# A change to a kernel

A Trainium2 kernel in Tile. Each change is traced through the code before it is run; then its result is given, and at the end why.

## The inputs

From the reference program:

~~~python
D_MODEL = 1024
BATCH = 1
SEQ = 2048
DEPTH = 1
EXPAND = 2
D_MIX = EXPAND * D_MODEL
GROUP_W = D_MIX // 2
RET_HEADS = 8
RET_HEAD_DIM = GROUP_W // RET_HEADS
CHUNK = 128
ROPE_THETA = 10000.0
POOL_WINDOWS = (2, 4, 8, 16)
N_POOL = len(POOL_WINDOWS)
POOL_C = GROUP_W // N_POOL
N_PROJ = 6
EPS = 1e-6
kernel_name = "hybrid_retention_pool_parallel_heads"
_drawn_inputs = setup_inputs
def setup_inputs(seed: int = 0) -> dict:
    key = jax.random.key(seed)
    ks = jax.random.split(key, 10)
    x = jax.random.normal(ks[0], (BATCH, SEQ, D_MODEL), jnp.float32)
    offs = jax.random.randint(ks[1], (BATCH, 1), 0, 1024, dtype=jnp.int32)
    positions = (offs + jnp.arange(SEQ, dtype=jnp.int32)[None, :]).astype(jnp.int32)
    w_in = jax.random.normal(ks[2], (DEPTH, D_MODEL, N_PROJ * GROUP_W), jnp.float32) * D_MODEL ** -0.5
    w_out = jax.random.normal(ks[3], (DEPTH, D_MIX, D_MODEL), jnp.float32) * D_MIX ** -0.5
    pool_w = jax.random.normal(ks[4], (DEPTH, N_POOL, POOL_C, POOL_C), jnp.float32) * POOL_C ** -0.5
    pool_scale = 1.0 + 0.1 * jax.random.normal(ks[5], (DEPTH, GROUP_W), jnp.float32)
    ret_norm_g = 1.0 + 0.02 * jax.random.normal(ks[6], (DEPTH, GROUP_W), jnp.float32)
    pre_norm_g = 1.0 + 0.02 * jax.random.normal(ks[7], (DEPTH, D_MODEL), jnp.float32)
    post_norm_g = 1.0 + 0.02 * jax.random.normal(ks[8], (DEPTH, D_MODEL), jnp.float32)
    return {"x": x, "positions": positions, "w_in": w_in, "w_out": w_out,
            "pool_w": pool_w, "pool_scale": pool_scale, "ret_norm_g": ret_norm_g,
            "pre_norm_g": pre_norm_g, "post_norm_g": post_norm_g}
def setup_inputs(seed=0):
    import zlib
    import numpy as np
    out = dict(_drawn_inputs(seed))
    spreads = {}
    factors = {}
    for name, (base, spread) in spreads.items():
        noise = np.random.default_rng([zlib.crc32(name.encode()), seed]).standard_normal(out[name].shape)
        drawn = base * np.exp(spread * noise) if base else spread * noise
        out[name] = __import__('jax').numpy.asarray(drawn.astype(out[name].dtype))
    for name, factor in factors.items():
        out[name] = (out[name] * factor).astype(out[name].dtype)
    return out
~~~

## The kernel

This version passes the check below. Parts that the changes do not touch are left out, as marked.

~~~python
import math
from contextlib import ExitStack
import numpy as np
import concourse.bass as bass
import concourse.tile as tile
from concourse import mybir
from concourse._compat import with_exitstack
F32 = mybir.dt.float32
F32R = mybir.dt.float32r
I32 = mybir.dt.int32
AF = mybir.ActivationFunctionType
ALU = mybir.AluOpType
P = 128
SEQ = 2048
DM = 1024
KT = DM // P
KH = KT // 2
BLK = 512
NBLK = SEQ // BLK
CPB = BLK // P
HEADS = 8
HD = 128
FT = 16
# ... lines 24 to 26 left out
HIST = 16
MAGIC = 12582912.0
RSQRT_SEED = 1597463007.0
PI_SAFE = 3.1415925
GAMMAS = [1.0 - 2.0 ** (-5.0 - h) for h in range(HEADS)]
C_ID, C_TRI, C_G2, C_EPS, C_CNT, C_INVF, C_SGN, C_HPI = 0, 128, 256, 264, 272, 336, 337, 338
C_W = 339
def _two_pi_parts():
    rest = 2.0 * math.pi
    parts = []
    for _ in range(3):
        m, e = math.frexp(rest)
        part = math.ldexp(math.floor(m * 256.0), e - 8)
        parts.append(part)
        rest -= part
    parts.append(float(np.float32(rest)))
    return parts
def _constants():
# ... lines 45 to 53 left out
    half = HD // 2
    expo = -(np.arange(half, dtype=np.float32) / np.float32(half))
    c[:, C_INVF] = np.tile(10000.0 ** expo.astype(np.float64), 2)
    c[:, C_SGN] = np.where(idx < half, -1.0, 1.0)
    c[:, C_HPI] = math.pi / 2.0
# ... lines 59 to 62 left out
def layer_kernel(ctx: ExitStack, tc: tile.TileContext, x, xt, pos, wt, wut, wo, pw, cols, postg, const, out):
    nc = tc.nc
    kp = ctx.enter_context(tc.tile_pool(name="kp", bufs=1))
    res = ctx.enter_context(tc.tile_pool(name="res", bufs=1))
    wp = ctx.enter_context(tc.tile_pool(name="wp", bufs=1))
    tmp = ctx.enter_context(tc.tile_pool(name="tmp", bufs=1))
    sml = ctx.enter_context(tc.tile_pool(name="sml", bufs=3))
    ps = ctx.enter_context(tc.tile_pool(name="ps", bufs=1, space=bass.MemoryType.PSUM))
    dr = ctx.enter_context(tc.tile_pool(name="dr", bufs=1, space=bass.MemoryType.DRAM))
    warm = kp.tile([P, 1], F32, name="warm")
    nc.vector.memset(warm, 0.0)
    nc.scalar.activation(out=warm, in_=warm, func=AF.Silu)
    cst = kp.tile([P, C_W], F32, name="cst")
    col = kp.tile([P, 3 * KT], F32, name="col")
    ones = kp.tile([P, P], F32, name="ones")
# ... lines 78 to 84 stand in the diff
    tabd = {b: dr.tile([P, 2, BLK], F32, name=f"tabd{b}", tag=f"tabd{b}") for b in (2, 3)}
    state = [kp.tile([P, HD], F32, name=f"state{h}", tag=f"state{h}") for h in range(HEADS)]
    hist = [kp.tile([P, HIST], F32, name=f"hist{f}", tag=f"hist{f}") for f in range(KT)]
    def X(name):
        return wp.tile([P, BLK], F32, name=name, tag="x", bufs=NX)
    def XH(name):
        return wp.tile([P, BLK], F32, name=name, tag="xh", bufs=NXH)
    def T(name):
        return tmp.tile([P, BLK + HIST], F32, name=name, tag="t", bufs=NT)
    def acc(name):
        return ps.tile([P, BLK], F32, name=name, tag="acc", bufs=4)
    def rps(name):
        return ps.tile([P, BLK], F32, name=name, tag="rt", bufs=4)
    def r32(ap):
        return ap.bitcast(F32R)
    def rsqrt(v, n, name):
        y = sml.tile([P, n], F32, name=f"y_{name}", tag=f"rsy{n}")
        t = sml.tile([P, n], F32, name=f"t_{name}", tag=f"rst{n}")
        nc.vector.tensor_scalar(out=y.bitcast(I32), in0=v.bitcast(I32), scalar1=-0.5, scalar2=RSQRT_SEED,
                                op0=ALU.mult, op1=ALU.add)
        for _ in range(3):
            nc.vector.scalar_tensor_tensor(out=t, in0=y, scalar=-0.5, in1=v, op0=ALU.mult, op1=ALU.mult)
            nc.vector.tensor_tensor(out=t, in0=t, in1=y, op=ALU.mult)
            nc.vector.scalar_tensor_tensor(out=y, in0=t, scalar=1.5, in1=y, op0=ALU.add, op1=ALU.mult)
        return y
    def split(hi, lo, val, eng=None):
        nc.scalar.copy(out=r32(hi), in_=val)
        (eng or nc.vector).tensor_tensor(out=r32(lo), in0=val, in1=hi, op=ALU.subtract)
    slots = []
    def slot():
        if slots:
            for stage in slots.pop(0):
                stage()
    def later(i, stage):
        while len(slots) <= i:
            slots.append([])
        slots[i].append(stage)
    class Resident:
        def __init__(self, n):
            self.n, self.raw, self.hi, self.lo = n, {}, {}, {}
        def tile(self, name):
            return res.tile([P, DM], F32, name=f"{name}_{self.n}", tag="rl", bufs=15)
        def pair(self, name):
            return [self.tile(f"{name}_{q}") for q in range(2)]
# ... lines 129 to 158 stand in the diff
                hi = res.tile([P, DM], F32, name=f"rh{p}{q}_{self.n}", tag="rh", bufs=14)
                lo = self.tile(f"rl{p}{q}")
                split(hi, lo, val[q], eng)
                self.hi[p].append(hi)
                self.lo[p].append(lo)
        def fetch(self, p, src):
            val = self.pair(f"m{p}")
            for q in range(2):
                view = src[q]
                dst = val[q] if len(view.shape) == 2 else val[q].rearrange("p (f c) -> p f c", f=2)
                nc.sync.dma_start(out=dst, in_=view)
            self.split(p, val)
    def load_h(r, b0, b1):
        b11 = r.pair("b11")
        b12 = [X(f"b12_{r.n}_{j}") for j in range(KH)]
        for q in range(2):
            nc.sync.dma_start(out=b11[q], in_=xt[b0, q])
            for j in range(2):
                nc.sync.dma_start(out=b12[2 * q + j], in_=xt[b1, q][:, j * BLK:(j + 1) * BLK])
        b22, b21 = r.pair("b22"), r.pair("b21")
        for q in range(2):
            nc.sync.dma_start(out=b22[q], in_=xt[b1, 2 + q])
# ... lines 181 to 199 stand in the diff
        src = {p: made[n, p] for p in range(1, 8) if (n, p) in made}
        if n >= 2:
            f0 = (n - 2) * KT
            src[1] = [o_view(f0, q, 0) for q in range(2)]
            src[2] = [o_view(f0 + KH, q, 0) for q in range(2)]
            src[3] = [o_view(f0 + KH, q, BLK) for q in range(2)]
        return src
    def combine_tile(n, j, b11, b12, b21, b22, keep):
        s = slice((j % 2) * BLK, (j % 2 + 1) * BLK)
        def put(p, t):
            nc.gpsimd.dma_start(out=made[n, p][j // 2][:, s], in_=t)
        def op(p, a, b, alu):
            t = T(f"c{n}{p}{j}")[:, :BLK]
            nc.vector.tensor_tensor(out=t, in0=a, in1=b, op=alu)
            put(p, t)
            return t
        if keep:
            for p, t in ((1, b11), (2, b21), (3, b22)):
                put(p, t)
        t1 = op(5, b11, b12, ALU.subtract)
        t2 = op(6, b22, t1, ALU.add)
# ... lines 221 to 230 left out
        combine_tile(1, j, t["b11"], t["b12"], t["b21"], t["b22"], True)
    def combine_o(n, j):
        f0, t = (n - 2) * KT, {}
        for name, f, c0 in (("b11", f0 + j, 0), ("b12", f0 + j, BLK), ("b22", f0 + KH + j, BLK),
                            ("b21", f0 + KH + j, 0)):
            t[name] = T(f"{name}_{n}{j}")[:, :BLK]
            nc.sync.dma_start(out=t[name], in_=wo[f, :, c0:c0 + BLK])
        combine_tile(n, j, t["b11"], t["b12"], t["b21"], t["b22"], False)
    class Unit:
# ... lines 240 to 243 left out
        def load(self):
            self.raw = {}
            def land(name, q):
                t, view = X(f"{name}_{self.name}"), self.quads[q]
                dst = t if len(view.shape) == 2 else t.rearrange("p (f t) -> p f t", f=KH)
                nc.sync.dma_start(out=dst, in_=view)
                self.raw[name] = t
                return dst
            s1 = land("S1", "21")
            s3 = land("S3", "11")
            nc.gpsimd.dma_start(out=s1, in_=self.quads["22"], accum_op=ALU.add)
            nc.gpsimd.dma_start(out=s3, in_=self.quads["21"], accum_op=ALU.add)
            for q in ("11", "12", "22"):
                land(q, q)
        def add(self, k, a, b, eng):
            t = X(f"s{k}_{self.name}")
            eng.tensor_tensor(out=t, in0=a, in1=b, op=ALU.add)
            self.raw[k] = t
        def split(self, p, k, eng=None):
            hi, lo = XH(f"h{p}_{self.name}"), X(f"l{p}_{self.name}")
            split(hi, lo, self.raw.pop(k), eng)
            self.op[p] = (hi, lo)
        def prep(self, i):
            raw = self.raw
            if i == 0:
                self.add("S2", raw["S1"], raw["11"], nc.vector)
            elif i == 1:
                self.split(1, "11")
            elif i == 2:
                self.add("S4", raw["S2"], raw["12"], nc.vector)
                self.split(6, "S2")
            elif i == 3:
                self.split(2, "12")
            elif i == 4:
                self.split(5, "S1")
            elif i == 5:
                self.split(7, "S3")
            elif i == 7:
                self.split(4, "22")
            elif i == 8:
                self.split(3, "S4")
        def product(self, p, r):
# ... lines 286 to 289 left out
            whi, wlo = self.op.pop(p)
# ... lines 291 to 317 left out
            elif p == 7:
                def c22(dst):
                    nc.vector.tensor_tensor(out=dst, in0=o, in1=self.x5, op=ALU.subtract)
# ... lines 321 to 323 left out
            elif p == 3:
                def c12(dst):
                    nc.vector.tensor_tensor(out=dst, in0=o, in1=self.u2, op=ALU.subtract)
                self.uses["12"](c12, False)
    def landed(c, in_psum, name):
        if in_psum:
            t = T(name)[:, :BLK]
            nc.scalar.copy(out=t, in_=c)
            return t
        t = T(name)[:, :BLK]
        c(t)
        return t
    def stats_rows(b, tiles):
        ss = sml.tile([P, 2 * CPB], F32, name=f"ss{b}", tag="ss", bufs=4)
        for st in range(CPB):
            for j in range(2):
                r = tiles(st, j)
# ... lines 341 to 379 stand in the diff
        nc.vector.tensor_tensor(out=v, in0=s2[:, :, 0], in1=s2[:, :, 1], op=ALU.add)
        return v
    def scale_h(b, ss, n=CPB):
        v = sml.tile([P, n], F32, name=f"ms{b}", tag=f"ms{n}")
        nc.vector.tensor_scalar(out=v, in0=ss, scalar1=1.0 / DM, scalar2=EPS, op0=ALU.mult, op1=ALU.add)
        return rsqrt(v, n, f"h{b}")
    def diagonals(b, rs):
        dg = T(f"dg{b}")
        dg3 = dg[:, :BLK].rearrange("p (s t) -> p s t", s=CPB)
        nc.vector.tensor_tensor(out=dg3, in0=ident.unsqueeze(1).broadcast_to([P, CPB, P]),
                                in1=rs.unsqueeze(2).broadcast_to([P, CPB, P]), op=ALU.mult)
        return dg
    rb = {}
    def spread_h(b, dg, keep):
        o = rps(f"rb{b}")
        nc.tensor.matmul(o, ones, dg[:, :BLK], start=True, stop=True)
        rb[b] = o
        if keep:
            rb[b] = T(f"rb{b}")[:, :BLK]
            nc.vector.tensor_copy(out=rb[b], in_=o)
    tabs = {}
    def table_tiles(b):
        tabs[b] = [tmp.tile([P, BLK], F32, name=f"{n}{b}", tag=n, bufs=2) for n in ("cos", "sin")]
        return tabs[b]
    def tables(b):
# ... lines 405 to 427 stand in the diff
    def rope(c, in_psum, b, name):
        o = T(f"rot_{name}")[:, :BLK]
        if in_psum:
            p = c
        else:
            c(o)
            p = o
        sw = T(f"sw_{name}")[:, :BLK]
        nc.scalar.copy(out=sw[0:64, :], in_=p[64:128, :])
        nc.scalar.copy(out=sw[64:128, :], in_=p[0:64, :])
        nc.vector.tensor_tensor(out=o, in0=p, in1=tabs[b][0], op=ALU.mult)
        nc.gpsimd.tensor_tensor(out=sw, in0=sw, in1=tabs[b][1], op=ALU.mult)
# ... lines 440 to 445 stand in the diff
            self.gam = GAMMAS[h] ** P
        def scores(self):
            n = self.n
            tp = rps(f"kt{n}")
            for c in chunks:
                nc.tensor.transpose(out=tp[:, c], in_=self.k[:, c], identity=ident)
            sp = rps(f"sp{n}")
            for c in chunks:
                nc.tensor.matmul(sp[:, c], self.k[:, c], self.q[:, c], start=True, stop=True)
            self.kn = T(f"kn{n}")[:, :BLK]
            nc.scalar.copy(out=self.kn, in_=tp)
            self.sT = T(f"sT{n}")[:, :BLK]
            nc.vector.scalar_tensor_tensor(out=self.sT.rearrange("p (c t) -> p c t", c=CPB),
                                           in0=sp.rearrange("p (c t) -> p c t", c=CPB),
                                           scalar=1.0 / self.gam, in1=tri4, op0=ALU.mult, op1=ALU.mult)
        def values(self):
            tp = rps(f"vt{self.n}")
            for c in chunks:
                nc.tensor.transpose(out=tp[:, c], in_=self.vT[:, c], identity=ident)
            self.v = T(f"vn{self.n}")[:, :BLK]
# ... lines 466 to 483 left out
        def outputs(self):
            n, b, h = self.n, self.b, self.h
            op = rps(f"op{n}")
            for i, c in enumerate(chunks):
                first = b == 0 and i == 0
# ... lines 489 to 491 left out
            if self.last is not None:
                nc.vector.scalar_tensor_tensor(out=state[h], in0=self.r[CPB - 1], scalar=self.gam, in1=self.last,
                                               op0=ALU.mult, op1=ALU.add)
            bst = sml.tile([P, CPB, 6], F32, name=f"bst{n}", tag="bst")
            mv = sml.tile([P, CPB, 2], F32, name=f"mv{n}", tag="mv")
            for i, c in enumerate(chunks):
                nc.vector.bn_stats(out=bst[:, i, :], in_=op[:, c])
                nc.vector.bn_aggr(out=mv[:, i, :], in_=bst[:, i, :])
            var = sml.tile([P, CPB], F32, name=f"var{n}", tag="var")
            nc.vector.tensor_scalar(out=var, in0=mv[:, :, 1], scalar1=cst[:, C_EPS + h:C_EPS + h + 1],
                                    scalar2=None, op0=ALU.add)
            rs = rsqrt(var, CPB, f"o{n}")
            self.on = T(f"on{n}")[:, :BLK]
            shift = sml.tile([P, CPB], F32, name=f"sh{n}", tag="sh")
            nc.vector.scalar_tensor_tensor(out=shift, in0=mv[:, :, 0], scalar=-1.0, in1=rs,
                                           op0=ALU.mult, op1=ALU.mult)
            for i, c in enumerate(chunks):
                nc.scalar.activation(out=self.on[:, c], in_=op[:, c], func=AF.Identity, scale=rs[:, i:i + 1],
                                     bias=shift[:, i:i + 1])
        def gated(self):
            tp = rps(f"ot{self.n}")
            for c in chunks:
# ... lines 514 to 520 stand in the diff
    def head_units(h, b0, b1):
        p0, p1 = Head(h, b0), Head(h, b1)
        def q0(c, i):
            p0.q = rope(c, i, b0, f"q{p0.n}")
        def q1(c, i):
            p1.q = rope(c, i, b1, f"q{p1.n}")
        def k0(c, i):
            p0.k = rope(c, i, b0, f"k{p0.n}")
        def k1(c, i):
            p1.k = rope(c, i, b1, f"k{p1.n}")
        def q1_last(c, i):
            q1(c, i)
            later(1, p0.scores)
            later(3, p1.scores)
        def silu(p, c, i):
            p.sg = T(f"sg{p.n}")[:, :BLK]
            if not i:
                c(p.sg)
                c = p.sg
            nc.scalar.activation(out=p.sg, in_=c, func=AF.Silu)
# ... lines 541 to 559 left out
    def pool_unit(f, b0, b1):
        g = f // 2
        win, E = WINDOWS[g], BLK + HIST
        sg, ub = {}, {}
        def gate(b):
            def use(c, i):
                t = T(f"gp{f}_{b}")[:, :BLK]
                if not i:
                    c(t)
                    c = t
                nc.scalar.activation(out=t, in_=c, func=AF.Silu)
                sg[b] = t
                mix(b)
            return use
        def values(b):
            def use(c, i):
                u = T(f"ub{f}_{b}")
                nc.scalar.copy(out=u[:, :HIST], in_=hist[f])
                if i:
                    nc.scalar.copy(out=u[:, HIST:], in_=c)
                else:
                    c(u[:, HIST:])
                nc.scalar.copy(out=hist[f], in_=u[:, BLK:])
                ub[b] = u
                mix(b)
            return use
        def mix(b):
            if b not in sg or b not in ub:
                return
            n, u = f"{f}_{b}", ub[b]
            src, step = u, 1
            while step < win:
                dst = T(f"w{n}_{step}")
                s0 = 2 * step - 1
                nc.gpsimd.tensor_tensor(out=dst[:, s0:], in0=src[:, s0:], in1=src[:, s0 - step:E - step], op=ALU.add)
                src, step = dst, 2 * step
            mx = T(f"mx{n}")[:, :BLK]
            nc.vector.scalar_tensor_tensor(out=mx, in0=src[:, HIST:], scalar=1.0 / win, in1=u[:, HIST:],
                                           op0=ALU.mult, op1=ALU.subtract)
            if b == 0:
                c0 = C_CNT + g * HIST
                nc.vector.tensor_tensor(out=mx[:, :HIST], in0=src[:, HIST:2 * HIST], in1=cst[:, c0:c0 + HIST],
                                        op=ALU.mult)
                nc.vector.tensor_tensor(out=mx[:, :HIST], in0=mx[:, :HIST], in1=u[:, HIST:2 * HIST],
# ... lines 604 to 616 stand in the diff
        rows = {"1": s, "2": s + 1}
        n = f"o{s}_{f0}"
        def place(t, q):
            j = int(q[1]) - 1
            return t[rows[q[0]]][:, j * BLK:(j + 1) * BLK]
        def store(q):
            def use(c, i):
                t = landed(c, i, f"pt{q}_{n}")
                nc.gpsimd.dma_start(out=place(part, q), in_=t)
            return use
        if not last:
            return Unit(n, quads, {q: store(q) for q in quads})
        o, parts = {}, {}
        s2 = sml.tile([P, 4], F32, name=f"s2_{n}", tag="s2")
        def fetch():
            for q in ("11", "22", "21", "12"):
                parts[q] = T(f"pt{q}_{n}")[:, :BLK]
# ... lines 634 to 652 stand in the diff
            rows_s = slice(0, 2) if nr == 2 else slice(k0, k0 + 1)
            v = sml.tile([P, nr], F32, name=f"ov{n}{k0}", tag=f"ov{nr}")
            s3 = s2.rearrange("p (s j) -> p s j", j=2)
            nc.vector.scalar_tensor_tensor(out=v, in0=s3[:, rows_s, 0], scalar=EPS, in1=s3[:, rows_s, 1],
                                           op0=ALU.add, op1=ALU.add)
            rs = rsqrt(v, nr, f"f{n}{k0}")
            for q in quads:
# ... lines 660 to 711 stand in the diff
        for h in range(HEADS):
            units += head_units(h, b0, b1)
            if h >= lead:
                units.append(pool.pop(0))
        return units + pool
    nc.vector.memset(ones, 1.0)
    for f in range(KT):
        nc.vector.memset(hist[f], 0.0)
    NS = SEQ // P
    phases = [mixer_units(0, 1, 2), mixer_units(2, 3, 2),
              [out_unit(s, 0, False) for s in range(0, NS, 2)],
              [out_unit(s, KT, True, s == NS - 2) for s in range(0, NS, 2)]]
# ... lines 724 to 747 stand in the diff
    def postg_tiles():
        for j, tag in enumerate(("cos", "sin")):
# ... lines 750 to 757 stand in the diff
              (1, last[1], 0): postg_tiles}
    for j in range(KH):
# ... lines 760 to 769 stand in the diff
        if after:
            src = sources(ph + 1)
            after.fetch(1, src[1])
        for at, p in enumerate((6, 2, 5, 7, 1, 4, 3)):
            if p != 1:
                u.product(p, r)
                if after:
                    after.fetch(p, src[p])
            elif same:
                nxt.product(1, r)
            slot()
            chores.get((ph, i, at), lambda: None)()
            if at < 2:
                u.prep(7 + at)
            if nxt is not None:
                if at < 6:
                    nxt.prep(at)
                elif n + 2 < len(line):
                    line[n + 2][2].load()
# ... lines 789 to 792 left out
def kernel(x, positions, w_in, w_out, pool_w, pool_scale, ret_norm_g, pre_norm_g, post_norm_g):
# ... lines 794 to 801 left out
    wut = win[:, 4, :].reshape(2, BLK, 4, 2, P).transpose(2, 0, 4, 3, 1).reshape(KT, P, DM)
    pw = np.asarray(pool_w).reshape(4, 2, P, 256).transpose(0, 2, 1, 3).reshape(4, P, BLK)
# ... lines 804 to 819 left out
~~~

## The check

Each version is built for the chip and then run in the instruction-level simulator with its race detector on. The run must end, and the outputs must be finite and agree with the reference within bounds. A version can fail by a data race, a semaphore race, a deadlock, NaN or inf, wrong values, a read of memory that it has not written, or a refusal by the build. The simulator fills memory that was never written with NaN and refuses most reads of bytes that still belong to an earlier tile. Tile gives a tile its slot at its first write; tiles of one tag take their slots in the order in which the code first writes them, while other ready work may be reordered; a deadlock over slots is found when the kernel is built. The race detector takes semaphore waits and drains, with what follows from them, as order. Queue order serves between TensorE's matmuls and transposes, except in the row-tile case below; on another engine it does not order a compute instruction's write after an earlier compute instruction's read, whatever the distance. It also counts as data races, when nothing orders them, two engines on one PSUM bank and 32-partition quadrant, reads included; two matmuls from different row tiles of one tiling mode into one bank and quadrant; and two Pool instructions in which different Q7 cores both read or both write the same 16 partitions, the cores being counted from each operand's start partition. A wait on an engine's compute instruction covers its earlier compute instructions. Most reads of SBUF or PSUM bytes last written under another tensor's name are refused, padding included.

## Change 1, to the kernel above

~~~diff
--- before.py
+++ after.py
@@ -78,7 +78,7 @@
     ident = cst[:, C_ID:C_ID + P]
     tri4 = cst[:, C_TRI:C_TRI + P].unsqueeze(1).broadcast_to([P, CPB, P])
     wf = [dr.tile([P, DM], F32, name=f"wf{f}", tag=f"wf{f}") for f in range(KT)]
-    yd = [dr.tile([P, FT, BLK], F32, name=f"yd{b}", tag=f"yd{b}") for b in range(NBLK)]
+    yd = [dr.tile([P, CPB, FT, P], F32, name=f"yd{b}", tag=f"yd{b}") for b in range(NBLK)]
     part = [dr.tile([P, DM], F32, name=f"part{s}", tag=f"part{s}") for s in range(SEQ // P)]
     made = {(n, p): [dr.tile([P, DM], F32, name=f"made{n}{p}{q}", tag=f"made{n}{p}{q}") for q in range(2)]
             for n, ps_ in ((1, range(1, 8)), (2, (4, 5, 6, 7)), (3, (4, 5, 6, 7))) for p in ps_}
@@ -129,30 +129,6 @@
         def at(self, p, j):
             s = slice((j % 2) * BLK, (j % 2 + 1) * BLK)
             return r32(self.hi[p][j // 2][:, s]), r32(self.lo[p][j // 2][:, s])
-        def combine(self, b11, b12, b21, b22):
-            def op(eng, name, a, b, alu):
-                t = self.pair(name)
-                for q in range(2):
-                    if b is b12 or a is b12:
-                        for j in range(2):
-                            s = slice(j * BLK, (j + 1) * BLK)
-                            aa = a[2 * q + j] if a is b12 else a[q][:, s]
-                            bb = b[2 * q + j] if b is b12 else b[q][:, s]
-                            eng.tensor_tensor(out=t[q][:, s], in0=aa, in1=bb, op=alu)
-                    else:
-                        eng.tensor_tensor(out=t[q], in0=a[q], in1=b[q], op=alu)
-                return t
-            t1 = op(nc.gpsimd, "t1", b11, b12, ALU.subtract)
-            t2 = op(nc.vector, "t2", b22, t1, ALU.add)
-            self.split(1, b11)
-            t4 = op(nc.vector, "t4", b21, t2, ALU.subtract)
-            self.split(6, t2)
-            t3 = op(nc.gpsimd, "t3", b12, b22, ALU.subtract)
-            self.split(2, b21)
-            self.split(5, t1)
-            self.split(7, t3)
-            self.split(4, t4, nc.gpsimd)
-            self.split(3, b22)
         def split(self, p, val, eng=None):
             self.hi[p], self.lo[p] = [], []
             for q in range(2):
@@ -181,19 +157,6 @@
         for q in range(2):
             nc.sync.dma_start(out=b21[q], in_=xt[b0, 2 + q])
         return b11, b12, b21, b22
-    def resident_h(r, loaded, b0, b1):
-        b11, b12, b21, b22 = loaded
-        def scale(ap, k, b):
-            nc.vector.scalar_tensor_tensor(out=ap, in0=ap, scalar=col[:, k:k + 1], in1=rb[b],
-                                           op0=ALU.mult, op1=ALU.mult)
-        half = [slice(j * BLK, (j + 1) * BLK) for j in range(2)]
-        for j in range(KH):
-            scale(b11[j // 2][:, half[j % 2]], j, b0)
-            scale(b12[j], j, b1)
-        for t, b in ((b22, b1), (b21, b0)):
-            for j in range(KH):
-                scale(t[j // 2][:, half[j % 2]], KH + j, b)
-        r.combine(b11, b12, b21, b22)
     def o_view(f, q, c0):
         return wo[f + 2 * q:f + 2 * q + 2, :, c0:c0 + BLK].rearrange("f p c -> p f c")
     def sources(n):
@@ -341,39 +304,6 @@
                 nc.sync.dma_start(out=r, in_=x[b * BLK + st * P:b * BLK + (st + 1) * P, j * BLK:(j + 1) * BLK])
                 nc.scalar.activation(out=r, in_=r, func=AF.Square, accum_out=ss[:, 2 * st + j:2 * st + j + 1])
         return ss
-    def first_stats(loaded):
-        b11, b12, b21, b22 = loaded
-        ss, total = rps("ss"), {}
-        def square(name, src, w):
-            t = res.tile([P, DM], F32, name=name, tag="rh", bufs=14)[:, :w]
-            nc.scalar.activation(out=t, in_=src, func=AF.Square)
-            return t
-        def add(b, t):
-            if b in total:
-                nc.vector.tensor_tensor(out=t, in0=t, in1=total[b], op=ALU.add)
-            total[b] = t
-        def pair(b, q, tiles):
-            add(b, square(f"sq{b}_{tiles[q].tensor.name}", tiles[q], DM))
-        for q in range(2):
-            pair(0, q, b11)
-            for j in range(2):
-                t = square(f"sq1_{q}{j}", b12[2 * q + j], BLK)
-                if (1, "h") in total:
-                    nc.vector.tensor_tensor(out=t, in0=t, in1=total[1, "h"], op=ALU.add)
-                total[1, "h"] = t
-        for q in range(2):
-            pair(1, q, b22)
-        for q in range(2):
-            pair(0, q, b21)
-        for b in (1, 0):
-            t = total[b]
-            nc.vector.tensor_tensor(out=t[:, :BLK], in0=t[:, :BLK], in1=t[:, BLK:], op=ALU.add)
-            if b:
-                nc.vector.tensor_tensor(out=t[:, :BLK], in0=t[:, :BLK], in1=total[1, "h"], op=ALU.add)
-            for c in range(CPB):
-                nc.tensor.matmul(ss[:, CPB * b + c:CPB * b + c + 1], t[:, c * P:(c + 1) * P], ones[:, 0:1],
-                                 start=True, stop=True)
-        return ss[:, :2 * CPB]
     def row_sums(b, ss):
         v = sml.tile([P, CPB], F32, name=f"rs{b}", tag="rs")
         s2 = ss.rearrange("p (s j) -> p s j", j=2)
@@ -405,23 +335,14 @@
         pi = T(f"pos{b}")[:, :BLK].bitcast(I32)
         nc.sync.dma_start(out=pi, in_=pos[:, b * BLK:(b + 1) * BLK].broadcast_to([P, BLK]))
         ang, kk = T(f"ang{b}")[:, :BLK], T(f"kk{b}")[:, :BLK]
-        nc.vector.tensor_scalar(out=ang, in0=pi, scalar1=cst[:, C_INVF:C_INVF + 1], scalar2=None, op0=ALU.mult)
-        nc.vector.tensor_scalar(out=kk, in0=ang, scalar1=1.0 / (2.0 * math.pi), scalar2=MAGIC,
-                                op0=ALU.mult, op1=ALU.add)
-        nc.vector.tensor_scalar(out=kk, in0=kk, scalar1=MAGIC, scalar2=None, op0=ALU.subtract)
-        for c in _two_pi_parts():
-            nc.vector.scalar_tensor_tensor(out=ang, in0=kk, scalar=-c, in1=ang, op0=ALU.mult, op1=ALU.add)
-        nc.vector.tensor_scalar(out=ang, in0=ang, scalar1=PI_SAFE, scalar2=-PI_SAFE, op0=ALU.min, op1=ALU.max)
-        if b in tabd:
-            cs, sn = T(f"cd{b}")[:, :BLK], T(f"sd{b}")[:, :BLK]
-        else:
-            cs, sn = table_tiles(b)
+        for step in angles(pi, ang, kk):
+            step()
+        cs, sn = T(f"cd{b}")[:, :BLK], T(f"sd{b}")[:, :BLK]
         nc.scalar.activation(out=sn, in_=ang, func=AF.Sin, scale=cst[:, C_SGN:C_SGN + 1])
         nc.scalar.activation(out=kk, in_=ang, func=AF.Abs)
         nc.scalar.activation(out=cs, in_=kk, func=AF.Sin, scale=-1.0, bias=cst[:, C_HPI:C_HPI + 1])
-        if b in tabd:
-            for i, t in enumerate((cs, sn)):
-                nc.gpsimd.dma_start(out=tabd[b][:, i, :], in_=t)
+        for i, t in enumerate((cs, sn)):
+            nc.gpsimd.dma_start(out=tabd[b][:, i, :], in_=t)
     def fetch_tables(b):
         for i, t in enumerate(table_tiles(b)):
             nc.sync.dma_start(out=t, in_=tabd[b][:, i, :])
@@ -440,6 +361,8 @@
         nc.vector.tensor_tensor(out=o, in0=o, in1=sw, op=ALU.add)
         return o
     chunks = [slice(c * P, (c + 1) * P) for c in range(CPB)]
+    def put_y(b, f, t):
+        nc.gpsimd.dma_start(out=yd[b][:, :, f, :], in_=t.rearrange("p (c t) -> p c t", c=CPB))
     class Head:
         def __init__(self, h, b):
             self.h, self.b, self.n = h, b, f"{h}_{b}"
@@ -514,7 +437,7 @@
                 nc.tensor.transpose(out=tp[:, c], in_=self.on[:, c], identity=ident)
             nc.vector.scalar_tensor_tensor(out=self.sg, in0=tp, scalar=col[:, KT + self.h:KT + self.h + 1],
                                            in1=self.sg, op0=ALU.mult, op1=ALU.mult)
-            nc.gpsimd.dma_start(out=yd[self.b][:, self.h, :], in_=self.sg)
+            put_y(self.b, self.h, self.sg)
     def w_quads(f1, f2):
         lo, hi = slice(0, BLK), slice(BLK, 2 * BLK)
         return {"11": f1[:, lo], "12": f1[:, hi], "21": f2[:, lo], "22": f2[:, hi]}
@@ -604,13 +527,12 @@
                                         op=ALU.subtract)
             nc.vector.scalar_tensor_tensor(out=mx, in0=mx, scalar=col[:, 2 * KT + f:2 * KT + f + 1], in1=sg[b],
                                            op0=ALU.mult, op1=ALU.mult)
-            nc.gpsimd.dma_start(out=yd[b][:, KT + f, :], in_=mx)
+            put_y(b, KT + f, mx)
         return Unit(f"up{f}_{b0}", w_quads(wf[f], wt[4 * HEADS + f]),
                     {"11": values(b0), "12": values(b1), "21": gate(b0), "22": gate(b1)})
     pg = []
     def y_quads(s, f0):
-        b, c0 = s // CPB, (s % CPB) * P
-        return [yd[b][:, f0 + KH * k:f0 + KH * (k + 1), c0:c0 + P] for k in range(2)]
+        return [yd[s // CPB][:, s % CPB, f0 + KH * k:f0 + KH * (k + 1), :] for k in range(2)]
     def out_unit(s, f0, last, final=False):
         a1, a2 = y_quads(s, f0), y_quads(s + 1, f0)
         quads = {"11": a1[0], "12": a1[1], "21": a2[0], "22": a2[1]}
@@ -634,19 +556,32 @@
                 nc.sync.dma_start(out=parts[q], in_=place(part, q))
         def adjust(q, t):
             nc.gpsimd.tensor_tensor(out=t, in0=t, in1=parts[q], op=ALU.subtract)
+        def square(q):
+            k = 2 * (int(q[0]) - 1) + int(q[1]) - 1
+            nc.scalar.activation(out=parts[q], in_=o[q], func=AF.Square, scale=1.0 / 32.0, accum_out=s2[:, k:k + 1])
         def total(q):
+            def use(c, i):
+                o[q] = landed(c, i, f"ot{q}_{n}")
+                nc.gpsimd.dma_start(out=o[q], in_=place(part, q), accum_op=ALU.add)
+                def sq():
+                    parts[q] = T(f"sq{q}_{n}")[:, :BLK]
+                    square(q)
+                later(2, sq)
+                if q == "12":
+                    later(2, lambda: finish(("11", "22", "21", "12")))
+            return use
+        def total_last(q):
             def use(c, i):
                 t = o[q] = T(f"ot{q}_{n}")[:, :BLK]
                 if i:
                     nc.vector.tensor_tensor(out=t, in0=c, in1=parts[q], op=ALU.add)
                 else:
                     c(t)
-                k = 2 * (int(q[0]) - 1) + int(q[1]) - 1
-                nc.scalar.activation(out=parts[q], in_=t, func=AF.Square, scale=1.0 / 32.0, accum_out=s2[:, k:k + 1])
-                if final and q == "21":
+                square(q)
+                if q == "21":
                     finish(("22", "21"))
                 elif q == "12":
-                    finish(("11", "12") if final else ("11", "22", "21", "12"))
+                    finish(("11", "12"))
             return use
         def finish(quads):
             k0, nr = int(quads[0][0]) - 1, len(quads) // 2
@@ -660,52 +595,61 @@
                 k, j = (int(q[0]) - 1 if nr == 2 else 0), int(q[1]) - 1
                 t = o[q]
                 row = rows[q[0]]
-                xr = T(f"xr{q}_{n}")[:, :BLK]
-                nc.sync.dma_start(out=xr, in_=x[row * P:(row + 1) * P, j * BLK:(j + 1) * BLK])
+                spot = (slice(row * P, (row + 1) * P), slice(j * BLK, (j + 1) * BLK))
+                if final:
+                    xr = T(f"xr{q}_{n}")[:, :BLK]
+                    nc.sync.dma_start(out=xr, in_=x[spot])
                 nc.vector.scalar_tensor_tensor(out=t, in0=t, scalar=rs[:, k:k + 1], in1=pg[j],
                                                op0=ALU.mult, op1=ALU.mult)
-                eng = nc.vector if final and q == "12" else nc.gpsimd
-                eng.tensor_tensor(out=t, in0=t, in1=xr, op=ALU.add)
-                nc.sync.dma_start(out=out[row * P:(row + 1) * P, j * BLK:(j + 1) * BLK], in_=t)
-        u = Unit(n, quads, {q: total(q) for q in quads})
+                if final:
+                    eng = nc.vector if q == "12" else nc.gpsimd
+                    eng.tensor_tensor(out=t, in0=t, in1=xr, op=ALU.add)
+                else:
+                    nc.gpsimd.dma_start(out=t, in_=x[spot], accum_op=ALU.add)
+                nc.sync.dma_start(out=out[spot], in_=t)
+        if not final:
+            return Unit(n, quads, {q: total(q) for q in quads})
+        u = Unit(n, quads, {q: total_last(q) for q in quads})
         u.fetch, u.adjust = fetch, adjust
         return u
     def landing(name, view):
         t = T(name)[:, :BLK]
         nc.sync.dma_start(out=t, in_=view)
         return t
-    def load_fold(g):
-        return {"p": landing(f"pr{g}", pw[g]),
-                **{(dh, ct): landing(f"wr{g}{dh}{ct}", wut[2 * g + dh][:, ct * BLK:(ct + 1) * BLK])
-                   for dh in range(2) for ct in range(2)}}
+    def load_fold(g, dh):
+        return [landing(f"wr{g}{dh}{ct}", wut[2 * g + dh][:, ct * BLK:(ct + 1) * BLK]) for ct in range(2)]
+    def load_pool(g):
+        return landing(f"pr{g}", pw[g])
     def halves(name, val):
         hi, lo = (T(f"{name}{k}")[:, :BLK] for k in "hl")
         split(hi, lo, val, nc.gpsimd)
         return hi, lo
-    def fold_pool_weights(g, raw):
-        phi, plo = halves(f"p{g}", raw["p"])
-        fold = {}
+    def fold_half(g, dh, pool, raw, fold):
+        phi, plo = pool
+        w = [halves(f"w{g}{dh}{ct}", raw[ct]) for ct in range(2)]
+        for j in range(2):
+            fold[j] = T(f"wf{g}{j}{dh}")[:, :BLK]
+        for kk in range(2):
+            o = rps(f"wf{g}_{dh}{kk}")
+            for e in range(2):
+                for ct in range(2):
+                    whi, wlo = w[ct]
+                    d0 = (2 * kk + e) * P
+                    ds = slice(d0, d0 + P)
+                    cs = slice(ct * 256, (ct + 1) * 256)
+                    oe = o[:, e * 256:(e + 1) * 256]
+                    nc.tensor.matmul(oe, r32(whi[:, ds]), r32(phi[:, cs]), start=(ct == 0), stop=False)
+                    nc.tensor.matmul(oe, r32(whi[:, ds]), r32(plo[:, cs]), start=False, stop=False)
+                    nc.tensor.matmul(oe, r32(wlo[:, ds]), r32(phi[:, cs]), start=False, stop=(ct == 1))
+            for j in range(2):
+                nc.scalar.copy(out=fold[j][:, kk * 256:(kk + 1) * 256].rearrange("p (e c) -> p e c", e=2),
+                               in_=o.rearrange("p (e c) -> p e c", e=2)[:, :, j * P:(j + 1) * P])
+        for j in range(2):
+            nc.gpsimd.dma_start(out=wf[2 * g + j][:, dh * BLK:(dh + 1) * BLK], in_=fold[j])
+    def fold_pool_weights(g):
+        pool = halves(f"p{g}", load_pool(g))
         for dh in range(2):
-            w = [halves(f"w{g}{dh}{ct}", raw[dh, ct]) for ct in range(2)]
-            for j in range(2):
-                fold[j] = T(f"wf{g}{j}{dh}")[:, :BLK]
-            for kk in range(2):
-                o = acc(f"wf{g}_{dh}{kk}")
-                for e in range(2):
-                    for ct in range(2):
-                        whi, wlo = w[ct]
-                        d0 = (2 * kk + e) * P
-                        ds = slice(d0, d0 + P)
-                        cs = slice(ct * 256, (ct + 1) * 256)
-                        oe = o[:, e * 256:(e + 1) * 256]
-                        nc.tensor.matmul(oe, r32(whi[:, ds]), r32(phi[:, cs]), start=(ct == 0), stop=False)
-                        nc.tensor.matmul(oe, r32(whi[:, ds]), r32(plo[:, cs]), start=False, stop=False)
-                        nc.tensor.matmul(oe, r32(wlo[:, ds]), r32(phi[:, cs]), start=False, stop=(ct == 1))
-                for j in range(2):
-                    nc.scalar.copy(out=fold[j][:, kk * 256:(kk + 1) * 256].rearrange("p (e c) -> p e c", e=2),
-                                   in_=o.rearrange("p (e c) -> p e c", e=2)[:, :, j * P:(j + 1) * P])
-            for j in range(2):
-                nc.gpsimd.dma_start(out=wf[2 * g + j][:, dh * BLK:(dh + 1) * BLK], in_=fold[j])
+            fold_half(g, dh, pool, load_fold(g, dh), {})
     def mixer_units(b0, b1, lead):
         units = []
         pool = [pool_unit(f, b0, b1) for f in range(KT)]
@@ -724,24 +668,147 @@
     line = [(ph, i, u) for ph, units in enumerate(phases) for i, u in enumerate(units)]
     last = {ph: len(units) - 1 for ph, units in enumerate(phases)}
     sides = [Resident(n) for n in range(4)]
+    def angles(pi, ang, kk):
+        def op(f, *a, **k):
+            return lambda: f(*a, **k)
+        ts, stt = nc.vector.tensor_scalar, nc.vector.scalar_tensor_tensor
+        return [op(ts, out=ang, in0=pi, scalar1=cst[:, C_INVF:C_INVF + 1], scalar2=None, op0=ALU.mult),
+                op(ts, out=kk, in0=ang, scalar1=1.0 / (2.0 * math.pi), scalar2=MAGIC, op0=ALU.mult, op1=ALU.add),
+                op(ts, out=kk, in0=kk, scalar1=MAGIC, scalar2=None, op0=ALU.subtract),
+                *[op(stt, out=ang, in0=kk, scalar=-c, in1=ang, op0=ALU.mult, op1=ALU.add) for c in _two_pi_parts()],
+                op(ts, out=ang, in0=ang, scalar1=PI_SAFE, scalar2=-PI_SAFE, op0=ALU.min, op1=ALU.max)]
     def first():
+        r, U, V = sides[0], line[0][2], line[1][2]
+        def wide(name):
+            return res.tile([P, DM], F32, name=name, tag="rh", bufs=14)
+        half = [slice(j * BLK, (j + 1) * BLK) for j in range(2)]
         nc.sync.dma_start(out=cst, in_=const)
-        tables(0)
-        r = sides[0]
-        raws = load_h(r, 0, 1)
+        pi, ang, kk = wide("pi").bitcast(I32), wide("ang"), wide("kk")
+        nc.sync.dma_start(out=pi, in_=pos[:, :DM].broadcast_to([P, DM]))
+        b11, b12, b21, b22 = load_h(r, 0, 1)
         nc.sync.dma_start(out=col, in_=cols)
-        fold = load_fold(0)
-        line[0][2].load()
-        ss = first_stats(raws)
-        tables(1)
-        fold_pool_weights(0, fold)
-        rs = scale_h("f", ss, 2 * CPB)
+        U.load()
+        raw = [load_pool(0), load_fold(0, 0), load_fold(0, 1)]
+        turn = angles(pi, ang, kk)
+        def square(name, src):
+            w = src.shape[-1]
+            t = wide(name)[:, :w]
+            nc.scalar.activation(out=t, in_=src, func=AF.Square)
+            return t
+        def add(a, b):
+            nc.vector.tensor_tensor(out=a, in0=a, in1=b, op=ALU.add)
+        def columns(t, b):
+            for c in range(CPB):
+                nc.tensor.matmul(ss[:, CPB * b + c:CPB * b + c + 1], t[:, c * P:(c + 1) * P], ones[:, 0:1],
+                                 start=True, stop=True)
+        ss = rps("ss")
+        for step in turn[:3]:
+            step()
+        t0 = square("q0", b11[0])
+        t1 = square("q1", b12[0])
+        u = square("q2", b12[1])
+        add(t1, u)
+        turn[3]()
+        u = square("q3", b11[1])
+        add(t0, u)
+        turn[4]()
+        for j in (2, 3):
+            add(t1, square(f"q{2 + j}", b12[j]))
+        turn[5]()
+        t2, u = square("q6", b22[0]), square("q7", b22[1])
+        add(t2, u)
+        add(t2[:, half[0]], t2[:, half[1]])
+        add(t1, t2[:, half[0]])
+        columns(t1, 1)
+        for q in range(2):
+            add(t0, square(f"q{8 + q}", b21[q]))
+        add(t0[:, half[0]], t0[:, half[1]])
+        columns(t0, 0)
+        turn[6]()
+        rs = scale_h("f", ss[:, :2 * CPB], 2 * CPB)
+        dg = wide("dg")
+        nc.vector.tensor_tensor(out=dg.rearrange("p (s t) -> p s t", s=2 * CPB),
+                                in0=ident.unsqueeze(1).broadcast_to([P, 2 * CPB, P]),
+                                in1=rs.unsqueeze(2).broadcast_to([P, 2 * CPB, P]), op=ALU.mult)
         for b in range(2):
-            spread_h(b, diagonals(b, rs[:, CPB * b:CPB * (b + 1)]), False)
-        resident_h(r, raws, 0, 1)
-        for k in range(6):
-            line[0][2].prep(k)
-        fold_pool_weights(1, load_fold(1))
+            rb[b] = rps(f"rb{b}")
+            nc.tensor.matmul(rb[b], ones, dg[:, half[b]], start=True, stop=True)
+        turn[7]()
+        U.prep(0)
+        U.prep(1)
+        pool = halves("p0", raw[0])
+        fold_half(0, 0, pool, raw[1], {})
+        def scale(ap, k, b):
+            nc.vector.scalar_tensor_tensor(out=ap, in0=ap, scalar=col[:, k:k + 1], in1=rb[b],
+                                           op0=ALU.mult, op1=ALU.mult)
+        def two(eng, name, a, b, alu):
+            t = [wide(f"{name}{q}") for q in range(2)] if b12 in (a, b) else r.pair(name)
+            for q in range(2):
+                if b12 in (a, b):
+                    for j in range(2):
+                        aa = a[2 * q + j] if a is b12 else a[q][:, half[j]]
+                        bb = b[2 * q + j] if b is b12 else b[q][:, half[j]]
+                        eng.tensor_tensor(out=t[q][:, half[j]], in0=aa, in1=bb, op=alu)
+                else:
+                    eng.tensor_tensor(out=t[q], in0=a[q], in1=b[q], op=alu)
+            return t
+        for j in range(KH):
+            scale(b11[j // 2][:, half[j % 2]], j, 0)
+        r.split(1, b11)
+        fold_half(0, 1, pool, raw[2], {})
+        U.product(1, r)
+        for j in range(KH):
+            scale(b12[j], j, 1)
+        t1 = two(nc.gpsimd, "t1", b11, b12, ALU.subtract)
+        U.prep(2)
+        U.prep(3)
+        for j in range(KH):
+            scale(b21[j // 2][:, half[j % 2]], KH + j, 0)
+        r.split(2, b21)
+        sides_trig(ang, kk)
+        for j in range(KH):
+            scale(b22[j // 2][:, half[j % 2]], KH + j, 1)
+        t2 = two(nc.vector, "t2", b22, t1, ALU.add)
+        t3 = two(nc.gpsimd, "t3", b12, b22, ALU.subtract)
+        r.split(6, t2)
+        U.product(2, r)
+        U.prep(4)
+        r.split(5, t1)
+        U.product(6, r)
+        t4 = two(nc.vector, "t4", b21, t2, ALU.subtract)
+        raw = [load_pool(1), load_fold(1, 0)]
+        U.product(5, r)
+        pool = halves("p1", raw[0])
+        U.prep(5)
+        r.split(7, t3)
+        V.load()
+        U.product(7, r)
+        U.prep(7)
+        r.split(4, t4)
+        fold_half(1, 0, pool, raw[1], {})
+        raw = load_fold(1, 1)
+        U.product(4, r)
+        U.prep(8)
+        r.split(3, b22)
+        V.prep(0)
+        V.prep(1)
+        fold_half(1, 1, pool, raw, {})
+        U.product(3, r)
+        V.prep(2)
+        V.prep(3)
+        V.product(1, r)
+        V.prep(4)
+        V.prep(5)
+        line[2][2].load()
+    def sides_trig(ang, kk):
+        half = [slice(j * BLK, (j + 1) * BLK) for j in range(2)]
+        t = [table_tiles(b) for b in range(2)]
+        for b in range(2):
+            nc.scalar.activation(out=t[b][1], in_=ang[:, half[b]], func=AF.Sin, scale=cst[:, C_SGN:C_SGN + 1])
+        nc.scalar.activation(out=kk, in_=ang, func=AF.Abs)
+        for b in range(2):
+            nc.scalar.activation(out=t[b][0], in_=kk[:, half[b]], func=AF.Sin, scale=-1.0,
+                                 bias=cst[:, C_HPI:C_HPI + 1])
     def stats_next(b):
         ss = stats_rows(b, lambda st, j: T(f"xs{b}_{st}{j}")[:, :BLK])
         later(4, lambda: spread_h(b, diagonals(b, scale_h(b, row_sums(b, ss))), True))
@@ -750,8 +817,8 @@
             t = tmp.tile([P, BLK], F32, name=f"pg{j}", tag=tag, bufs=2)
             nc.sync.dma_start(out=t, in_=postg[:, j * BLK:(j + 1) * BLK].broadcast_to([P, BLK]))
             pg.append(t)
-    chores = {(0, 1, 0): lambda: fold_pool_weights(2, load_fold(2)),
-              (0, 2, 0): lambda: fold_pool_weights(3, load_fold(3)),
+    chores = {(0, 1, 0): lambda: fold_pool_weights(2),
+              (0, 2, 0): lambda: fold_pool_weights(3),
               (0, 4, 0): lambda: stats_next(2), (0, 5, 0): lambda: stats_next(3),
               (0, 7, 0): lambda: tables(2), (0, 8, 0): lambda: tables(3),
               (0, last[0], 0): lambda: fetch_tables(2), (0, last[0], 1): lambda: fetch_tables(3),
@@ -760,10 +827,11 @@
         chores[0, 10 + 3 * j, 1] = lambda j=j: combine_h(j, 2, 3)
         chores[1, 4 + 2 * j, 1] = lambda j=j: combine_o(2, j)
         chores[1, 13 + 2 * j, 1] = lambda j=j: combine_o(3, j)
-    first()
-    line[1][2].load()
-    line[0][2].product(1, sides[0])
+    with tc.manual_schedule():
+        first()
     for n, (ph, i, u) in enumerate(line):
+        if n == 0:
+            continue
         nxt = line[n + 1][2] if n + 1 < len(line) else None
         r, same = sides[ph], i < last[ph]
         after = None if same or ph + 1 == len(phases) else sides[ph + 1]
~~~

### Trace

1. Hunks in order.
- `yd` becomes `[P, CPB, FT, P]` in DRAM.
- `Resident.combine`, `resident_h` and `first_stats` go; `first()` takes over their work.
- `tables` uses `angles` and always writes `tabd`.
- `put_y` replaces two DMA stores; `y_quads` is re-indexed.
- `total` adds `part` by accumulating DMA and defers the square and `finish`; `total_last` keeps the old path for the final unit; `x` is accumulated by DMA when not final.
- The fold is cut into `fold_half`, with PSUM tag `rt` in place of `acc`.
- `first()` is written in explicit order under `tc.manual_schedule()`, with tags `rh` (14), `rl` (15), `x`, `xh`, `t`, `cos`, `sin`.
- The loop skips `n == 0`.

2. `yd` layout. `put_y` writes `yd[b][:, :, f, :]`, shape [128,4,128], from `t.rearrange("p (c t) -> p c t", c=CPB)`, also [128,4,128]. The read `yd[s // CPB][:, s % CPB, f0+KH*k : f0+KH*(k+1), :]` is [128,4,128]. For s=5, f0=8, k=1 it takes block 1, chunk 1, features 12..15; the old form took columns 128:256 of the same features. `land` sees three dims and splits its destination with f=KH. Same values.

3. Statistics. `t1` gathers squares of `b12[0..3]` (widths 512), then `t2[:, half[0]]`, the folded squares of `b22`: eight feature tiles of block 1. `t0` gathers `b11[0..1]` and `b21[0..1]`, then folds its halves: block 0. `columns(t1, 1)` writes columns 4..7 of `ss`, `columns(t0, 0)` columns 0..3. Does a later `start=True` in that bank spoil earlier columns? Each column is one complete matmul, and `first_mm` clears bits, not data, as the Trainium skill's PSUM page states. All eight columns are written before `scale_h` reads them.

4. Angles. `_two_pi_parts` yields 4 parts, so `angles` has 3+4+1 = 8 steps. `turn[:3]`, 3, 4, 5, 6, 7 all run, before `sides_trig`. `pi` spans positions 0..1023, which are blocks 0 and 1. Sines read `ang`, Abs overwrites `kk`, then cosines read `kk`. `tabs[0]` and `tabs[1]` exist before `U.product(2)`, the first product that can finish an output quadrant.

5. `two` uses `b12 in (a, b)`. Does list equality trip on tile comparison? `b12` has 4 entries and the other lists 2, so unequal lengths give False without comparing elements; identity gives True for t1 and t3. t1 and t3 go to `rh`, t2 and t4 to `rl`.

6. Slots of `rh` in program order. Up to `dg` there are pi, ang, kk, ten squares and dg: exactly 14 even without reuse. After `dg`: ang, kk = 2. Split 1 makes 4; t1 makes 6; split 2 makes 8; `sides_trig` frees two, 6; t3, 8; split 6, 10; split 5, 12, then t1 is released, 10; split 7, 12, then t3 is released, 10; split 4, 12; split 3, 14. It fits with nothing to spare.

7. Slots of `rl`. b11, b22, b21 = 6; split 1, 8; t1 releases b11, 6; split 2, 8; t2, 10; split 6, 12; split 5, 14. Then t4 needs two: t4[0] is the 15th. Its subtraction is the last use of b21[0] and t2[0], so t4[1] finds a slot; 12 remain live. Split 7, 14. Split 4: lo[0] is the 15th, t4[0] is released, lo[1] the 15th again. Split 3 repeats this with b22. Peak 15 of 15, and every release precedes the waiting write in program order.

8. Slots of `x`. NX stands in left-out lines. b12 (4) plus `U.load` (5) = 9; S2, 10; l1, 11, then raw 11 is released; product 1 releases l1, 9; S4, 10; l6, 11, then 10; l2, 11, then 10. The unchanged loop sets a floor: six survivors (l6, l2, l5, l7, 22, S4) plus five loads is 11. `line[2][2].load()` also ends at 11. The new peak does not exceed what the loop demands.

9. PSUM `rt`, 4 slots: ss, rb0, rb1, then the fold's `o` one at a time. `rb[0]` lives to the b21 scaling, `rb[1]` to the b22 scaling, so at least one slot remains and each fold tile is released by its two copies. Within a fold, e=0 ends with `stop=(ct == 1)` before e=1 starts, so the cleared bits hurt no open sum.

10. Slots of `t`: NT is unseen. First fold: raw 5, halves to 7 then 6, weight halves to 8, fold 10. The old `fold_pool_weights(0, fold)` had the same ladder, and later folds now hold only one half's raw tiles. No total can be formed.

11. Scaling and order of use. b11 is scaled before `r.split(1)`, b12 before t1, b21 before `r.split(2)` and t4, b22 before t2, t3 and `r.split(3)`. U's preps: 1 before product 1, 2 and 3 before products 6 and 2, 4 before 5, 5 before 7, 7 before 4, 8 before 3. The order of products 2 and 6 is exchanged against the loop's (6, 2, ...). Both presumably draw on product 1; the deciding branches are left out. The printed ones, `self.x5` at 7 and `self.u2` at 3, come after both.

12. Loop entry. At n=1 V has product 1 and preps 0..5, `line[2]` is loaded, and the loop loads `line[3]`. No printed chore has key (0, 0, ...). `slot()` is not called during U, so any stage queued there runs later than before. The printed `q1_last` queues only once its c is delivered; U's role is left out.

13. `total`. `landed` writes o, the DMA accumulates `part`, `sq` reads it two slots on. Could the accumulate lose against the copy or the square? They touch one tile, so Tile's tracked dependencies put semaphore waits between them, which the skill's DMA page asks for around accumulating DMAs. For "12", `sq` is appended before `finish` in the same slot; the other quadrants' squares are queued at earlier products and popped no later. Unit NS-4's finish drains in the final unit's slots. `adjust` is absent for non-final units, so `part` is added once; phase 2 units already lacked `fetch` and `adjust`.

14. `finish`, not final: t is scaled, `x[spot]` accumulates into it, then the store reads t; all one tile. Final keeps the old arithmetic, with `total_last` giving "21" then "12".

15. Weighing. No printed line yields a fault. The riskiest new access is t4[1] in the full `rl` tag; it closes because `eng.tensor_tensor(out=t[q], in0=a[q], in1=b[q], op=alu)` for q=0 ends b21[0] and t2[0]. Residual risk lies in NT under the fixed order and in the hidden product branches. The forecast is a pass; a slot deadlock would be the next likeliest result.

Verdict before the run: it passes the check (chance of passing: 75 in 100).

### Result

The version passed the check.

## Why change 1 passed

A near version deadlocked:

~~~text
DeadlockException: Deadlock detected!
Tile w301l_1171 (needed by I-1173, InstTensorTensor from kernel.py::112) is waiting for a slot of tag 't' of pool 'tmp' (bufs=16); all of that tag's slots are held by kn0_1_1007, on0_0_1092, p3h_1162, p3l_1163, rot_q0_1_744, sT0_1_1009, sg0_0_1057, sg0_1_994, u2_qk1_0_1143, vn0_1_1150, w300h_1166, w300l_1167, w301h_1170, wr301_1156, wr310_1158, wr311_1160.
Tile b_vg1_0_1468 (needed by I-1469, InstMatmult from kernel.py::259) is waiting for a slot of tag 'acc' of pool 'ps' (bufs=4); all of that tag's slots are held by a_qk1_0_1026, a_vg1_0_1387, b_qk1_0_1129, c_qk1_0_1301.
[cut]
~~~

From that version to this one (the hunks that bear on the fault; 7 others are left out):

~~~diff
--- before.py
+++ after.py
@@ -617,8 +617,8 @@
         nc.sync.dma_start(out=t, in_=view)
         return t
-    def load_fold(g):
-        return {"p": landing(f"pr{g}", pw[g]),
-                **{(dh, ct): landing(f"wr{g}{dh}{ct}", wut[2 * g + dh][:, ct * BLK:(ct + 1) * BLK])
-                   for dh in range(2) for ct in range(2)}}
+    def load_fold(g, dh):
+        return [landing(f"wr{g}{dh}{ct}", wut[2 * g + dh][:, ct * BLK:(ct + 1) * BLK]) for ct in range(2)]
+    def load_pool(g):
+        return landing(f"pr{g}", pw[g])
     def halves(name, val):
         hi, lo = (T(f"{name}{k}")[:, :BLK] for k in "hl")
@@ -648,8 +648,7 @@
             nc.gpsimd.dma_start(out=wf[2 * g + j][:, dh * BLK:(dh + 1) * BLK], in_=fold[j])
     def fold_pool_weights(g):
-        raw, fold = load_fold(g), {}
-        pool = halves(f"p{g}", raw["p"])
+        pool = halves(f"p{g}", load_pool(g))
         for dh in range(2):
-            fold_half(g, dh, pool, raw, fold)
+            fold_half(g, dh, pool, load_fold(g, dh), {})
     def mixer_units(b0, b1, lead):
         units = []
~~~

The place where the near version failed is tag `t`, while a pool-weight fold overlaps the first heads. The rule comes from the check's text and the message: a tile takes its slot at its first write, and waits if all of the tag's slots are held.

In the near version `raw, fold = load_fold(g), {}` landed both halves' weights before the first half was folded. Its message gives `bufs=16` and 16 holders. Eight belong to fold 3: `p3h`, `p3l`, `w300h`, `w300l`, `w301h`, `wr301`, `wr310`, `wr311`. The other eight are head tiles and `u2_qk1_0`. `w301l` needs a seventeenth slot. `wr310` and `wr311` are not used until the second half. Matmul `b_vg1_0` meanwhile lacks an `acc` slot.

The passing version writes `fold_half(g, dh, pool, load_fold(g, dh), {})`, so those two tiles are absent in the first half. The fold then holds 6 tiles, 7 with `w301l`, 6 once `wr301` is released, and 8 with the two `wf` tiles. With eight others that is exactly 16 (this sum is from the code, not run).

The earlier passing kernel also landed all five raw tiles. It took its fold PSUM from `acc`; what protected it is not settled by the printed lines.

On a chip. No chip run of this version is shown, and a pass in the simulator leaves that open.

The trace in hindsight. The forecast was right. Step 10 touched the deciding place: "later folds now hold only one half's raw tiles" is true and is what prevents the deadlock, but the step stopped at "No total can be formed" and gave this no weight. Step 15 instead chose `t4[1]` in `rl`; its count of 15 holds on recount, as do the 14 in `rh` and 11 in `x`. Step 10 rested on the unseen `NT`, which the near version's message puts at 16. Step 11 guessed with "presumably" about hidden product branches, and step 12 left U's role open. The pass settles for the simulator the doubts over `NT`, the exchanged products 2 and 6, and stages queued during U.

To carry over. When a helper that borrows slots from a shared tag runs beside other work, count the tiles it holds at each new write, including inputs loaded early for a later half, and add the longest-held tiles of the neighbouring work.
